# Two modulated retention-Fourier layers, then joint token mixing and SwiGLU feed-forward layers

A Trainium2 kernel in Tile, and a series of changes to it. Each change is traced through the code, then its result is given.

The kernel keeps 512 tokens as eight column blocks of 128 partitions and splits the operands given to `mm` into `hi` and `lo` F32R parts, so that `mm` forms three products per contraction step in PSUM. The weights of `wload` arrive by DMA into four `raw` slots and are split by ScalarE and VectorE or GpSimd into four `whi` and four `wlo` slots of the pool `wp`. In the part that the changes touch, `out_part` multiplies `mixp` by the output weights, `sink2` gathers the sums in `z`, and `out_end` normalises a half of 256 columns into `hlast` for the last `ffn`. Dependences between engines are derived from tile accesses, and a slot passes to a new tile only after every access to its old tile.

## The inputs

The reference program's inputs, by name, type and shape:

~~~text
x: float32 [1, 512, 1024]
c: float32 [1, 1024]
norm1_g: float32 [2, 1024]
norm2_g: float32 [2, 1024]
ada_w: float32 [2, 1024, 6144]
ada_b: float32 [2, 6144]
w_in: float32 [2, 1024, 7168]
w_fourier: float32 [2, 1024, 1024]
w_ret: float32 [2, 1024, 1024]
w_out: float32 [2, 1024, 1024]
ffn_up: float32 [2, 1024, 5632]
conv_w: float32 [2, 3, 5632]
conv_b: float32 [2, 5632]
ffn_down: float32 [2, 2816, 1024]
final_g: float32 [1024]
c_2: float32 [1, 1024]
ctx_2: float32 [1, 256, 1024]
c_ctx_2: float32 [1024]
w_mod_2: float32 [1, 1024, 9216]
b_mod_2: float32 [1, 9216]
norm_pre_2: float32 [1, 3, 1024]
norm_post_2: float32 [1, 3, 1024]
ffn_w_in_2: float32 [1, 2, 1024, 5632]
ffn_w_out_2: float32 [1, 2, 2816, 1024]
w_in_2: float32 [1, 1024, 2064]
w_out_2: float32 [1, 1024, 1024]
conv_w_2: float32 [1, 3, 512]
conv_b_2: float32 [1, 512]
w_q_2: float32 [1, 4, 128, 128]
w_k_2: float32 [1, 4, 128, 128]
i_bias_2: float32 [1, 2, 4]
f_bias_2: float32 [1, 2, 4]
head_norm_2: float32 [1, 512]
pool_w_2: float32 [1, 4, 128, 128]
pool_scale_2: float32 [1, 512]
~~~

## The kernel

This version passes the check below. Parts that the changes do not touch are left out, as marked.

~~~python
import math
from contextlib import ExitStack
import numpy as np
import concourse.bass as bass
import concourse.tile as tile
from concourse import mybir
from concourse._compat import with_exitstack
from concourse.masks import make_identity
F32 = mybir.dt.float32
F32R = mybir.dt.float32r
BF16 = mybir.dt.bfloat16
I32 = mybir.dt.int32
AF = mybir.ActivationFunctionType
ALU = mybir.AluOpType
PSUM = bass.MemoryType.PSUM
P = 128
D = 1024
KD = D // P
S = 512
DEPTH = 2
DFF = 2816
NPAIR = DFF // P
HEADS = 4
CTX = 256
T2 = CTX + S
EPS = 1e-6
# ... lines 27 to 29 left out
HALVES = [(0, 256), (256, 512)]
RGUESS = 1596981248.0
RA, RB, RC, RD = -3.957985960161154, 4.58417016965793, -0.8428823065236795, 1.486394837158597
LEAD = 0.3741598747514828
WMAX = 1056
COLS = [
# ... lines 36 to 40 left out
COFF = {}
# ... lines 42 to 45 left out
NCOLS = _o
@with_exitstack
def tile_two_blocks(ctx: ExitStack, tc: tile.TileContext, I, out):
    nc = tc.nc
    pe, act, dve, pool_e, sp = nc.tensor, nc.scalar, nc.vector, nc.gpsimd, nc.sync
    cst = ctx.enter_context(tc.tile_pool(name="cst", bufs=1))
    xp = ctx.enter_context(tc.tile_pool(name="xp", bufs=1))
    wp = ctx.enter_context(tc.tile_pool(name="wp", bufs=4))
    hp = ctx.enter_context(tc.tile_pool(name="hp", bufs=8))
    tp = ctx.enter_context(tc.tile_pool(name="tp", bufs=6))
    crs = ExitStack()
    crp = crs.enter_context(tc.tile_pool(name="crp", bufs=1, side="right"))
    pp = ctx.enter_context(tc.tile_pool(name="pp", bufs=6, space=PSUM))
    sp_ = ctx.enter_context(tc.tile_pool(name="spp", bufs=2, space=PSUM))
    dp = ctx.enter_context(tc.tile_pool(name="dp", bufs=1, space=bass.MemoryType.DRAM))
    uid = [0]
    def nm(s):
        uid[0] += 1
        return f"{s}_{uid[0]}"
    def T(n=S, tag="t", pool=None, dt=F32, p=P, bufs=None):
        t = (pool or tp).tile([p, n], dt, tag=tag, name=nm(tag), bufs=bufs)
        return t
    def PS(n=S, tag="mm"):
        pool = pp if tag == "mm" else sp_
        return pool.tile([P, 512], F32, tag=tag, name=nm(tag))[:, :n]
    def f(ap):
        return ap.bitcast(F32)
    ident = cst.tile([P, P], F32, name="ident")
    make_identity(nc, ident)
    identL = cst.tile([P, P], F32, name="identL")
    dve.tensor_scalar(identL, ident, LEAD, None, op0=ALU.mult)
    meanc = cst.tile([P, 3], F32, name="meanc")
# ... lines 78 to 80 left out
    zero = cst.tile([1, P], BF16, name="zero")
    dve.memset(zero, 0.0)
    def col(name, i):
        o = COFF[name] + i
        return cols[:, o:o + 1]
    bgq = []
    bgr = [0.0, 0.0]
    def wload(src, n, p=P, eng=None, per=1):
        raw = wp.tile([P, WMAX], F32, tag="raw", name=nm("raw"), bufs=4)
        sp.dma_start(raw[:p, :n] if per == 1 else raw[:p, :n].rearrange("p (m c) -> p m c", m=per), src)
        w = wsplit(raw[:p, :n], n, p, eng)
        bgr[0] += bgr[1]
        while bgr[0] >= 1.0:
            bgr[0] -= 1.0
            if bgq:
                bgq.pop(0)()
        return w
    def wsplit(raw, n, p=P, eng=None):
        hi = wp.tile([P, WMAX], F32R, tag="whi", name=nm("whi"))
        lo = wp.tile([P, WMAX], F32R, tag="wlo", name=nm("wlo"))
        act.activation(hi[:p, :n], raw, AF.Copy)
        (eng or dve).tensor_tensor(lo[:p, :n], raw, f(hi[:p, :n]), op=ALU.subtract)
        return hi[:p, :n], lo[:p, :n]
    def whold(src, n, slots):
        raw = wp.tile([P, WMAX], F32, tag="raw", name=nm("raw"), bufs=4)
        sp.dma_start(raw[:, :n], src)
        hi, lo = slots()
        act.activation(hi, raw[:, :n], AF.Copy)
        dve.tensor_tensor(lo, raw[:, :n], f(hi), op=ALU.subtract)
        return hi, lo
    def wk(w, k, width=P):
        return w[0][:, k * width:(k + 1) * width], w[1][:, k * width:(k + 1) * width]
    def split(src, hi, lo, eng=None):
        act.activation(hi, src, AF.Copy)
        (eng or dve).tensor_tensor(lo, src, f(hi), op=ALU.subtract)
    def mm(outs, ws, first=True, last=True, more=False):
        if more:
            first = False
        n = len(ws)
        for k, (wh, wl) in enumerate(ws):
            for ps, r in outs:
                pe.matmul(ps, lhsT=wh, rhs=r[k][0], start=first and k == 0, stop=False, skip_group_check=more)
                pe.matmul(ps, lhsT=wh, rhs=r[k][1], start=False, stop=False, skip_group_check=more)
            for ps, r in outs:
                pe.matmul(ps, lhsT=wl, rhs=r[k][0], start=False, stop=last and k == n - 1,
                          skip_group_check=more)
    def rsqrt_small(m, n, tag="sy"):
# ... lines 128 to 144 left out
    def mean_sq(parts, n):
        nt = n // P
        pm = PS(nt, "sm")
        pe.matmul(pm, lhsT=zero, rhs=zero[:, 0:nt], start=True, stop=False)
        for i, (sq, mc) in enumerate(parts):
            for t in range(nt):
                pe.matmul(pm[:, t:t + 1], lhsT=sq[:, t * P:(t + 1) * P], rhs=meanc[:, mc:mc + 1],
                          start=False, stop=i == len(parts) - 1 and t == nt - 1)
        return pm
    def bcast(y, n):
        pr = PS(n, "sm")
        for t in range(n // P):
            pe.matmul(pr[:, t * P:(t + 1) * P], lhsT=y[:, t:t + 1].to_broadcast([P, P]), rhs=identL,
                      start=True, stop=True)
        return pr
    def rstd_bcast(parts, n):
        return bcast(rsqrt_small(mean_sq(parts, n), n // P), n)
    def sumsq(tiles, n, scale=None, tail=2, na=1):
        both = T() if scale else T(S, "acc", bufs=1)
        parts = [both[:, i * n:(i + 1) * n] for i in range(na)]
        for k, t in enumerate(tiles):
            sc = scale(k) if scale else 1.0
            if k < na:
                act.activation(parts[k], t, AF.Square, scale=sc)
                continue
            sq = T()[:, :n]
            act.activation(sq, t, AF.Square, scale=sc)
            acc = parts[k % na]
            if k >= len(tiles) - tail:
                parts.append(sq)
            elif scale:
                dve.tensor_tensor(acc, acc, sq, op=ALU.add)
            elif k == na:
# ... lines 178 to 181 left out
    def cut(tiles, c):
        return [t[:, c[0]:c[1]] for t in tiles]
    def hslots(n, tags=("hh", "hl"), pool=None):
        return [((pool or hp).tile([P, n], F32R, tag=tags[0], name=nm(tags[0]), bufs=8),
                 (pool or hp).tile([P, n], F32R, tag=tags[1], name=nm(tags[1]), bufs=8)) for _ in range(KD)]
    def scale_shift(tiles, R, G, SH, h, c):
        n = c[1] - c[0]
        for k, t in enumerate(tiles):
            hi, lo = h[k][0][:, c[0]:c[1]], h[k][1][:, c[0]:c[1]]
            tt = T()[:, :n]
            dve.scalar_tensor_tensor(tt, t, G(k), R, op0=ALU.mult, op1=ALU.mult)
            act.activation(hi, tt, AF.Identity, bias=SH(k))
            dve.scalar_tensor_tensor(lo, tt, SH(k), f(hi), op0=ALU.add, op1=ALU.subtract)
    def norm_part(tiles, c, G, SH, h, tail=1):
        xs = cut(tiles, c)
        R = rstd_bcast(sumsq(xs, c[1] - c[0], tail=tail), c[1] - c[0])
        scale_shift(xs, R, G, SH, h, c)
    def silu_row(src, pool):
        b = pool.tile([P, D], F32, tag="crow", name=nm("crow"))
        sg = wp.tile([P, WMAX], F32, tag="raw", name=nm("csig"), bufs=4)[:, :D]
        sp.dma_start(b, src.to_broadcast([P, D]))
        act.activation(sg, b, AF.Sigmoid)
        dve.tensor_tensor(b, b, sg, op=ALU.mult)
        return b
    def modcols(src, dsts, idx, raws=None):
        for n_, i in enumerate(idx):
            if raws:
                raw = raws[n_]
            else:
                raw = wp.tile([P, WMAX], F32, tag="raw", name=nm("ada"), bufs=4)
# ... lines 212 to 218 left out
    def drain_bg(rate):
        while bgq:
            bgq.pop(0)()
        bgr[1] = rate
    def mcols(r, c):
        return [(hi[:, c[0]:c[1]], lo[:, c[0]:c[1]]) for hi, lo in r]
    def mtiles(srcs, rhs, parts, ws=None, mid=None):
        ws = ws or [wload(s_, D) for s_ in srcs]
        pss = [PS() for _ in srcs]
        for c in parts:
            for w, ps in zip(ws, pss):
                mm([(ps[:, c[0]:c[1]], mcols(rhs, c))], [wk(w, k) for k in range(KD)])
                if mid and ps is pss[1]:
                    mid()
                    mid = None
        return pss
    def whole(hl, n):
        t = T()[:, :n]
        dve.tensor_tensor(t, f(hl[0]), f(hl[1]), op=ALU.add)
        return t
    def combos(B, slot, out_, ks, n, third=True):
        for k in ks:
            b11, b12 = whole(B[0][k], n), whole(B[1][k], n)
            t1 = T()[:, :n]
            dve.tensor_tensor(t1, b12, b11, op=ALU.subtract)
            b22 = whole(B[3][k], n)
            if third:
                dve.tensor_tensor(b12, b22, b12, op=ALU.subtract)
            t2 = T()[:, :n]
            dve.tensor_tensor(t2, b22, t1, op=ALU.subtract)
            b21 = whole(B[2][k], n)
            dve.tensor_tensor(b21, b21, t2, op=ALU.subtract)
            for i_, t in ((0, t1), (1, t2), (2, b12), (3, b21)):
                if third or i_ != 2:
                    out_[i_].append(slot())
                    split(t, *out_[i_][-1])
    def third(B, out_, n):
        for k in range(4):
            b12, b22 = whole(B[1][k], n), whole(B[3][k], n)
            dve.tensor_tensor(b22, b22, b12, op=ALU.subtract)
            out_[2].append(B[1][k])
            split(b22, *B[1][k])
    def quad_w(srcs):
        ra, rb = (wp.tile([P, WMAX], F32, tag="raw", name=nm("raw"), bufs=4)[:, :D] for _ in (0, 1))
# ... lines 263 to 266 left out
        A = wsplit(ra, D)
        dve.tensor_tensor(rb[:, 0:S], ra[:, 0:S], rb[:, 0:S], op=ALU.subtract)
        dve.tensor_tensor(ra[:, 0:S], w1, ra[:, 0:S], op=ALU.subtract)
        S12 = [wp.tile([P, WMAX], F32R, tag=t_, name=nm(t_)) for t_ in ("whi", "wlo")]
        for i, src in ((1, ra[:, 0:S]), (0, w1)):
            split(src, *(t_[:, i * S:(i + 1) * S] for t_ in S12))
        dve.tensor_tensor(ra[:, S:D], ra[:, S:D], ra[:, 0:S], op=ALU.subtract)
        S3A = wsplit(rb, D)
        S4 = wsplit(ra[:, S:D], S)
        return A, S12, S3A, S4
    def quad(w, B, tc_, n, mid=None):
# ... lines 278 to 280 left out
        def four(w, o_):
            return [wk(w, 4 * o_ + k) for k in range(4)]
        pa, pb, pc = PS(n), PS(n), PS(n)
        if 2 * n <= S:
            t, u2 = T(), T()[:, n:2 * n]
            s1, u3 = t[:, 0:n], t[:, n:2 * n]
        else:
            s1, u2, u3 = (T()[:, :n] for _ in range(3))
        mm([(pa, B11)], four(A, 0))
        act.activation(s1, pa, AF.Copy)
        mm([(pb, T2)], four(S12, 1))
        dve.tensor_tensor(u2, s1, pb, op=ALU.add)
        mm([(pc, T1)], four(S12, 0))
        mm([(pb, T3)], four(S3A, 0), more=True)
        dve.tensor_tensor(u3, s1, pb, op=ALU.add)
        dve.tensor_tensor(u3, u3, pc, op=ALU.add)
        mm([(pa, B21)], four(A, 1), more=True)
        mm([(pb, T4)], four(S3A, 1), more=True)
        if mid:
            mid()
        dve.tensor_tensor(s1, s1, pb, op=ALU.add)
        mm([(pc, B22)], four(S4, 0), more=True)
        dve.tensor_tensor(u2, u2, pc, op=ALU.add)
        return pa, u2, t if 2 * n <= S else s1, u3
    def head_ws(up, nh):
        return {(j, half): wload(up[half * NPAIR + j], D, eng=pool_e) for j in range(nh) for half in (0, 1)}
    def ffn(segs, up, down, groups, act_fn, sink, fp, bufs, heads, tails, hold=True,
            ws=None, start=None, before_tail=None, mid=None, defer=False, seven=None, ahead=2):
        order = []
        for j in range(NPAIR):
            order.append(("p", 0, j))
            for gi, (a, b) in enumerate(groups[:-1]):
                if min(b + ahead, NPAIR) - 1 == j:
                    order.append(("d", gi, 0))
        hid = {}
        nh, hparts = heads
        first = {}
        ws = ws or head_ws(up, nh)
        ws = {jh: [wk(w, k) for k in range(KD)] for jh, w in ws.items()}
        xs_ = ExitStack()
        xw = None
        for j, half in [(j, half) for j in range(nh) for half in (0, 1)]:
            if (j, half) not in ws:
                xw = xw or xs_.enter_context(tc.tile_pool(name=nm("dw"), bufs=1, side="right"))
                raw = wp.tile([P, WMAX], F32, tag="raw", name=nm("raw"), bufs=4)
                sp.dma_start(raw[:, :D], up[half * NPAIR + j])
                ws[j, half] = []
                for i in (0, 1):
                    hl = [xw.tile([P, S], F32R, name=nm("dw")) for _ in (0, 1)]
                    split(raw[:, i * S:(i + 1) * S], *hl, eng=pool_e)
                    ws[j, half] += [wk(hl, k) for k in range(4)]
        for si, c in hparts:
            for j in range(nh):
                for half in (0, 1):
                    if (j, half, si) not in first:
                        first[j, half, si] = PS(segs[si][0])
                    mm([(first[j, half, si][:, c[0]:c[1]], mcols(segs[si][1], c))],
                       ws[j, half])
                if mid:
                    mid()
# ... lines 341 to 345 left out
        def hid_slots(hl=None):
            hl = hl or [fp.tile([P, total], F32R, tag=t_, name=nm("dh"), bufs=bufs) for t_ in ("dh0", "dl0")]
            at = [sum(n for n, _ in segs[:si]) for si in range(len(segs))]
            return hl, [tuple(t[:, o:o + n] for t in hl) for o, (n, _) in zip(at, segs)]
        some = {}
        def down_w(m, a, b, eng=None):
            nb = (b - a) * P
            per = D // nb
            if per < 2:
                return wload(down[m][:, a * P:b * P], nb, eng=eng)
            if m % per == 0:
                some[a] = wload(down[m:m + per, :, a * P:b * P].rearrange("m p c -> p m c"), per * nb, eng=eng, per=per)
            o = m % per * nb
            return tuple(t[:, o:o + nb] for t in some[a])
        ready = {}
        def quad_prep(j):
            ready[j] = quad_w([up[j], up[NPAIR + j]])
        for at, (kind, gi, j) in enumerate(order):
            coming = None
            if seven and at + 1 < len(order) and order[at + 1][0] == "p" and order[at + 1][2] >= nh + 2:
                coming = lambda j=order[at + 1][2]: quad_prep(j)
            if kind == "p" and seven and nh <= j < nh + 2:
                seven["sums"](j - nh)
            if kind == "p" and seven and j == nh + 2 and "third" in seven:
                seven["third"]()
            if kind == "p" and seven and j >= nh + 2:
                hl, hid[j] = hid_slots(seven["last"] if j == NPAIR - 1 and "last" in seven else None)
                seven["fn"](*quad(ready.pop(j), seven["B"], seven["T"], seven["n"], coming), hl)
                if j == NPAIR - 1:
                    seven["end"]()
            elif kind == "p":
                if j < nh:
                    pss = [[first[j, half, si] for si in range(len(segs))] for half in (0, 1)]
                else:
                    pss = [[PS(n) for n, _ in segs] for _ in (0, 1)]
# ... lines 381 to 403 left out
        if hold:
            tw = hs_.enter_context(tc.tile_pool(name=nm("tw"), bufs=8))
            held = [whold(down[m][:, a * P:b * P], nb,
                          lambda: [tw.tile([P, nb], F32R, tag=t_, name=nm(t_)) for t_ in ("twh", "twl")])
# ... lines 408 to 411 left out
        for ti, (si, c, after) in enumerate(tails):
            def tail_ws(m):
                return held[m] if hold else down_w(m, a, b, pool_e if si else dve)
            def tail_mm(m, w, ps, k0, k1):
                mm([(ps, mcols([hid[j][si] for j in range(a + k0, a + k1)], c))],
                   [wk(w, k) for k in range(k0, k1)], first=k0 == 0, last=k1 == b - a)
# ... lines 418 to 438 left out
    def x_tile(dt=F32):
        return xp.tile([P, KD * S], dt, tag="x", name=nm("xb"))
    def x_cols(t):
        return [t[:, k * S:(k + 1) * S] for k in range(KD)]
# ... lines 443 to 446 left out
    stp = sts.enter_context(tc.tile_pool(name="stp", bufs=6, side="right"))
    def ada_load(i):
        t = stp.tile([P, D], F32, tag="ada", name=nm("ada"))
        sp.dma_start(t, I["adaT"][0][i])
        return t
    ada = {i: ada_load(i) for i in (8, 0)}
    cols = cst.tile([P, NCOLS], F32, name="cols")
    sp.dma_start(cols, I["cols"])
    mods = []
    for l in range(DEPTH):
        raw = cst.tile([P, 48], F32, name=f"modr{l}")
        mod = cst.tile([P, 48], F32, name=f"mod{l}")
        g1 = cst.tile([P, 16], F32, name=f"gm{l}")
        mods.append((raw, mod, g1))
    def mod1(l, idx, raws=None):
        modcols(I["adaT"][l], [(crow, mods[l][0], 48)], idx, raws)
    def fin1(l, a, b):
        raw, mod, gm = mods[l]
        o = COFF["adab"] + l * 48
        dve.tensor_tensor(mod[:, a:b], raw[:, a:b], cols[:, o + a:o + b], op=ALU.add)
        for c0, gname, dst in ((8, "n1g", 0), (32, "n2g", 8)):
            if a <= c0 < b:
                go = COFF[gname] + l * 8
                dve.scalar_tensor_tensor(gm[:, dst:dst + 8], mod[:, c0:c0 + 8], 1.0,
                                         cols[:, go:go + 8], op0=ALU.add, op1=ALU.mult)
    def token_mix(l, h, after, before_tail, ws, mo, mp, mid=None):
# ... lines 473 to 475 left out
        with tc.tile_pool(name=f"ret{l}", bufs=1) as rp:
            cosT = rp.tile([P, S], F32, name=nm("cosT"))
            sinT = rp.tile([P, S], F32, name=nm("sinT"))
            sp.dma_start(cosT, I["rope_c"])
            sp.dma_start(sinT, I["rope_s"])
            def qk_of(hd):
                srcs = [win[8 + 2 * hd], win[9 + 2 * hd], win[16 + 2 * hd], win[17 + 2 * hd]]
                if hd == 0 and l == 0:
                    return hq["qk0"]
                if hd == 0:
                    return mtiles(srcs, h, HALVES, ws, mid)
                return mtiles(srcs[:2], h, [(0, S)]) + mtiles(srcs[2:], h, [(0, S)])
            def yr_slot():
                return [mp.tile([P, S], F32R, tag=t_, name=nm(t_), bufs=8) for t_ in ("yrh", "yrl")]
            pend = []
            def rot(pss, nme):
                r = []
                for e in (0, 1):
# ... lines 494 to 497 left out
                    hi = rp.tile([P, S], F32R, tag=f"{nme}h{e}", name=nm(nme))
                    lo = rp.tile([P, S], F32R, tag=f"{nme}l{e}", name=nm(nme))
# ... lines 500 to 502 left out
            def qk_rot(hd, qq=None):
                qk = qq + mtiles([win[16 + 2 * hd], win[17 + 2 * hd]], h, [(0, S)]) if qq else qk_of(hd)
                return rot(qk[:2], "q"), rot(qk[2:], "k")
            q, kk = qk_rot(0)
            for hd in range(HEADS):
                dm = rp.tile([P, 896], F32, tag="dm", name=nm("dm"))
# ... lines 509 to 511 left out
                for lt in range(4):
# ... lines 513 to 523 left out
                    hi = rp.tile([P, 256], F32R, tag="vh", name=nm("vh"), bufs=4)
                    lo = rp.tile([P, 256], F32R, tag="vl", name=nm("vl"), bufs=4)
# ... lines 526 to 531 left out
                def scores(lt):
# ... lines 533 to 537 left out
                    hi = rp.tile([P, S], F32R, tag="ph", name=nm("ph"), bufs=3)
                    lo = rp.tile([P, S], F32R, tag="pl", name=nm("pl"), bufs=3)
                    split(t, hi, lo)
                    return hi, lo
                def values(lt, pr):
                    for e in (0, 1):
                        mm([(py[e], [pr])], [(vt[lt][0][:, e * P:(e + 1) * P], vt[lt][1][:, e * P:(e + 1) * P])],
                           first=lt == 0, last=lt == 3)
                sg, prs = [], []
                for e in (0, 1):
# ... lines 548 to 554 left out
                    s_ = rp.tile([P, S], F32, tag=f"sg{e}", name=nm("sg"))
# ... lines 556 to 568 left out
                acc = rp.tile([P, S], F32, tag="acc", name=nm("acc"))
# ... lines 570 to 581 left out
                def norm_head(acc=acc, yg=yg):
                    R = rstd_bcast([(acc, 1)], S)
                    for e in (0, 1):
                        hi, lo = yr_slot()
                        dve.tensor_tensor(yg[e], yg[e], R, op=ALU.mult)
                        split(yg[e], hi, lo)
                        yr.append((hi, lo))
# ... lines 589 to 591 left out
        pq = mo.enter_context(tc.tile_pool(name=f"pq{l}", bufs=1))
        with tc.tile_pool(name=f"fou{l}", bufs=1) as fp:
            gt_ = fp.tile([P, 317], F32, name=nm("dftg"))
            sp.dma_start(gt_, I["dft_g"])
            tabs = []
            for n_ in ("dft_c", "dft_s"):
                raw = wp.tile([P, WMAX], F32, tag="raw", name=nm("raw"), bufs=4)
                sp.dma_start(raw[:, :516], I[n_])
                hi = fp.tile([P, 516], F32R, name=nm("tbh"))
                lo = fp.tile([P, 516], F32R, name=nm("tbl"))
                split(raw[:, :516], hi, lo)
                tabs.append((hi, lo))
            asp = [[fp.tile([P, 8, 2], F32R, name=nm("asp")) for _ in (0, 1)] for st in (0, 1)]
            first_s = fp.tile([P, 8, 2], F32, name=nm("firsts"))
            def seq(outs, src, tab):
                mm([(outs, [(tab[0][:, st * 258:(st + 1) * 258], tab[1][:, st * 258:(st + 1) * 258])
                            for st in (0, 1)])], src)
            def split_bias(ps, bias, p):
                hi = pq.tile([P, 258], F32R, name=nm("pqh"))
                lo = pq.tile([P, 258], F32R, name=nm("pql"))
# ... lines 612 to 617 left out
            for half in (0, 1):
                uc = fp.tile([P, 4, 258], F32, tag="uc", name=nm("uc"))
                Ue, Uo = [], []
                for g in range(4):
# ... lines 622 to 625 left out
                    ue = fp.tile([P, 256], F32, tag="ue", name=nm("ue"), bufs=5)
                    uo = fp.tile([P, 256], F32, tag="uo", name=nm("uo"), bufs=5)
# ... lines 628 to 632 left out
                for st in (0, 1):
# ... lines 634 to 640 left out
                    for dst, c0 in ((Ac, 0), (As, 65)):
                        hi = fp.tile([P, 4, 63], F32R, tag="ah", name=nm("ah"), bufs=4)
                        lo = fp.tile([P, 4, 63], F32R, tag="al", name=nm("al"), bufs=4)
# ... lines 644 to 650 left out
                first = fp.tile([P, 2], F32, tag="first", name=nm("first"), bufs=2)
# ... lines 652 to 662 left out
            first = fp.tile([P, 2], F32, tag="first", name=nm("first"), bufs=2)
# ... lines 664 to 667 left out
        with tc.tile_pool(name=f"mrg{l}", bufs=1) as gp:
            mg = []
            for m in range(8):
                rw = wp.tile([P, WMAX], F32, tag="raw", name=nm("rwf"), bufs=4)
# ... lines 672 to 676 left out
                wfs = gp.tile([16, P], F32, tag="wfs", name=nm("wfs"), bufs=1)
                sp.dma_start(wfs, I["wfS"][l, m])
                wfsh = gp.tile([16, P], F32R, tag="wfsh", name=nm("wfsh"), bufs=1)
                wfsl = gp.tile([16, P], F32R, tag="wfsl", name=nm("wfsl"), bufs=1)
# ... lines 681 to 705 left out
                hi = gp.tile([P, S], F32R, name=nm("mgh"))
                lo = gp.tile([P, S], F32R, name=nm("mgl"))
                split(sa, hi, lo)
                mg.append((hi, lo))
            def out_part(m, w, k0, c):
                ps = PS(c[1] - c[0])
                mm([(ps, mcols(mg[k0:k0 + 4], c))], [wk(w, k) for k in range(4)])
                dve.scalar_tensor_tensor(x[m][:, c[0]:c[1]], ps, mod[:, 16 + m:17 + m],
                                         x[m][:, c[0]:c[1]], op0=ALU.mult, op1=ALU.add)
            for m in range(8):
                out_part(m, wload(I["woutT"][l, m][:, 0:512], 512), 0, (0, S))
            held = [whold(I["woutT"][l, m][:, 512:1024], 512,
                          lambda: [mp.tile([P, S], F32R, tag=t_, name=nm(t_), bufs=8) for t_ in ("yrh", "yrl")])
# ... lines 719 to 728 left out
    def conv(ps, wname, bname, wi, bi, n, taps):
        t = T()[:, :n]
        act.activation(t, ps, AF.Identity, bias=col(bname, bi), scale=col(wname, taps[1] + wi))
        dve.scalar_tensor_tensor(t[:, 1:n], ps[:, 0:n - 1], col(wname, taps[0] + wi), t[:, 1:n],
                                 op0=ALU.mult, op1=ALU.add)
        dve.scalar_tensor_tensor(t[:, 0:n - 1], ps[:, 1:n], col(wname, taps[2] + wi), t[:, 0:n - 1],
                                 op0=ALU.mult, op1=ALU.add)
        return t
    c2rows = []
    m2r = cst.tile([P, 2, 72], F32, name="m2r")
    m2 = cst.tile([P, 2, 72], F32, name="m2")
    G2 = cst.tile([P, 2, 24], F32, name="G2")
    Z2 = cst.tile([P, 2, 24], F32, name="Z2")
    def mod2(i):
        if not c2rows:
            c2rows.append(silu_row(I["c2"], crp))
        if i < 40 and len(c2rows) < 2:
            c2rows.append(silu_row(I["cc"], hq["pool"]))
        modcols(I["wmodT"], [(c2rows[0], m2r[:, 0, :], 72)] + ([(c2rows[1], m2r[:, 1, :], 40)] if i < 40 else []), [i])
    hq = {}
    def n1(l):
        raw, mod, gm = mods[l]
        hq["h"] = hslots(S)
        return lambda c: norm_part(x, c, lambda k: gm[:, k:k + 1], lambda k: mod[:, k:k + 1], hq["h"])
    def n2(l):
        raw, mod, gm = mods[l]
        hq["h"] = hslots(S)
        return lambda c: norm_part(x, c, lambda k: gm[:, 8 + k:9 + k], lambda k: mod[:, 24 + k:25 + k], hq["h"])
# ... lines 757 to 773 left out
    fgG = cst.tile([P, 8], F32, name="fgG")
# ... lines 775 to 795 left out
    def start0(mp):
# ... lines 797 to 805 left out
        R = rstd_bcast([(acc, 0)], S)
# ... lines 807 to 809 left out
        def first_w(m):
            w = wload(win[m], D, eng=pool_e if m % 2 else dve)
            wks.append([wk(w, k) for k in range(KD)])
        def held_w(m):
            rw = wp.tile([P, WMAX], F32, tag="raw", name=nm("raw"), bufs=4)
            sp.dma_start(rw[:, :D], win[m])
            ks = []
            for j in (0, 1):
                hi, lo = (mp.tile([P, S], F32R, tag=t_, name=nm(t_), bufs=8) for t_ in ("yrh", "yrl"))
                split(rw[:, j * S:(j + 1) * S], hi, lo)
                ks += [wk((hi, lo), k) for k in range(4)]
            wks.append(ks)
# ... lines 822 to 856 left out
    for l in range(DEPTH):
        raw, mod, gm = mods[l]
        mo = ExitStack()
        mp = mo.enter_context(tc.tile_pool(name=f"mix{l}", bufs=1))
# ... lines 861 to 875 left out
        def after_mix(c):
            if nxt[0] is None:
                nxt[0] = n2(l)
            nxt[0](c)
        nextw = {}
        def before_mix_tail():
            drain_bg(0.0)
            nextw["ffn"] = head_ws(I["upT"][l], 2)
# ... lines 884 to 894 left out
        def before_ffn_tail():
            drain_bg(0.0)
            if l == 0:
                hq["ws"] = [wload(I["winT"][1][m], D) for m in (8, 9, 16, 17)]
            else:
                hq["ws"] = head_ws(I["up2T"][0], 2)
        def geglu(pa, pb, j, n):
            taps = [l * 132 + i * 44 for i in range(3)]
            a = conv(pa, "convw", "convb", j, l * 44 + j, n, taps)
            b = conv(pb, "convw", "convb", 22 + j, l * 44 + 22 + j, n, taps)
            act.activation(a, a, AF.Gelu)
            dve.tensor_tensor(a, a, b, op=ALU.mult)
            return a
        def sink1(si, m, ps, c, first):
            dve.scalar_tensor_tensor(x[m][:, c[0]:c[1]], ps, mod[:, 40 + m:41 + m], x[m][:, c[0]:c[1]],
                                     op0=ALU.mult, op1=ALU.add)
        nx = [None]
        def after_ffn(c, l=l, nx=nx):
            if l == 0:
                if nx[0] is None:
                    nx[0] = n1(1)
                nx[0](c)
            else:
                between(c)
        hd_ = (3, [(0, c) for c in HALVES])
        with tc.tile_pool(name=f"ffn{l}", bufs=1) as fp:
# ... lines 921 to 924 left out
    def pre(tiles, c, w_, j, h):
        norm_part(tiles, c, lambda k: G2[:, w_, 8 * j + k:8 * j + k + 1],
                  lambda k: m2[:, w_, 24 * j + k:24 * j + k + 1], h)
    def post(tiles, zt, c, w_, j, tail=2, on_dve=()):
        n = c[1] - c[0]
        zs, xs = cut(zt, c), cut(tiles, c)
        R = rstd_bcast(sumsq(zs, n, tail=tail), n)
        for k in range(KD):
            dve.scalar_tensor_tensor(zs[k], zs[k], Z2[:, w_, 8 * j + k:8 * j + k + 1], R,
                                     op0=ALU.mult, op1=ALU.mult)
            (dve if k in on_dve else pool_e).tensor_tensor(xs[k], xs[k], zs[k], op=ALU.add)
    def swiglu(pa, pb, j, n):
        s_ = T()[:, :n]
        act.activation(s_, pa, AF.Sigmoid)
        dve.tensor_tensor(s_, s_, pa, op=ALU.mult)
        dve.tensor_tensor(s_, s_, pb, op=ALU.mult)
        return s_
    def swiglu_quad(pa, c12, c21, c22, hl):
        n = hl[0].shape[1] // 2
        one = 2 * n <= S
# ... lines 945 to 955 left out
    def sink2(zs):
        def go(si, m, ps, c, first):
            zz = zs[si][m][:, c[0]:c[1]]
            if first:
                act.activation(zz, ps, AF.Copy)
            else:
                dve.tensor_tensor(zz, zz, ps, op=ALU.add)
        return go
    CC = (0, CTX)
    crs.close()
    cps = ExitStack()
    cp = cps.enter_context(tc.tile_pool(name="ctxp", bufs=1, side="right"))
    xcs = ExitStack()
    xcp = xcs.enter_context(tc.tile_pool(name="xcp", bufs=1, side="right"))
    def xc_tile(dt=F32):
        return xcp.tile([P, KD * CTX], dt, tag="xc", name=nm("xcb"))
    def xc_load(t):
        for k in range(KD):
            sp.dma_start(t[:, k * CTX:(k + 1) * CTX], I["ctxT"][:, k * CTX:(k + 1) * CTX])
        return [t[:, k * CTX:(k + 1) * CTX] for k in range(KD)]
# ... lines 976 to 979 left out
    xd = dp.tile([P, KD * S], F32, name="xd")
# ... lines 981 to 996 left out
    zcp = zcs.enter_context(tc.tile_pool(name="zcp", bufs=1, side="right"))
    z = [zcp.tile([P, S], F32, name=nm("z")) for k in range(KD)]
    zc = [zcp.tile([P, CTX], F32, name=nm("zc")) for k in range(KD)]
    with tc.tile_pool(name="ffa", bufs=1) as fp:
        def lat_end(c):
            if hn2[0] is None:
                hn2[0] = hslots(S)
            post(x, z, c, 0, 0)
            pre(x, c, 0, 1, hn2[0])
        def ctx_end(c):
            post(xc, zc, c, 1, 0)
        qs = ExitStack()
        qp = qs.enter_context(tc.tile_pool(name="qp", bufs=1, side="right"))
        tz = qp.tile([P, 9 * N3], F32R, name=nm("tc"))
        places = []
        def slot():
            if not places:
                for t, n in ((xc_tile(F32R), KD * CTX), (x_tile(F32R), KD * S), (tz, 9 * N3)):
                    places.extend(t[:, o:o + N3] for o in range(0, n - N3 + 1, N3))
            return places.pop(), places.pop()
        Ts = [[], [], [], []]
        B = [mcols(h[0:4], (0, N3)), hr[0:4], mcols(h[4:8], (0, N3)), hr[4:8]]
        def sums(i):
            combos(B, slot, Ts, (2 * i, 2 * i + 1), N3, third=False)
        def reload():
            x[:] = x_cols(x_tile())
            for k in range(KD):
                sp.dma_start(x[k], xd[:, k * S:(k + 1) * S])
            xc[:] = xc_load(xc_tile())
# ... lines 1026 to 1035 left out
    with tc.tile_pool(name="ml", bufs=1) as mp, tc.tile_pool(name="ml2", bufs=1) as mp2:
        rows = mp.tile([36, 2], F32, name="rowc")
        sp.dma_start(rows, I["rowc"])
        dmk = mp.tile([P, 2, P], F32, name="dmk")
        sp.dma_start(dmk, I["dmk2"])
        wq = mp.tile([P, 4, P], F32, name="wq")
        wkk = mp.tile([P, 4, P], F32, name="wkk")
        sp.dma_start(wq, I["wq"])
        sp.dma_start(wkk, I["wk"])
        va = [mp.tile([P, 4, 130], F32, name=f"va{t}") for t in range(6)]
        gt = mp.tile([P, 6, 2, 36], F32, name="gt")
# ... lines 1047 to 1049 left out
        aT = mp.tile([P, 6, 36], F32, name="aT")
        eT = mp.tile([P, 4, 36], F32, name="eT")
        Mh = mp.tile([36, S], F32R, name="Mh")
        Ml = mp.tile([36, S], F32R, name="Ml")
        idr = mp.tile([36, 36], F32R, name="idr")
        act.activation(idr, ident[:36, :36], AF.Copy)
        so = [mp2.tile([P, S], F32, name=nm("so")) for _ in range(4)]
        us = [mp2.tile([P, T2], F32, name=nm("us")) for _ in range(4)]
        mixp = [None] * 8
        def mix_slot(m):
            mixp[m] = (hp.tile([P, S], F32R, tag="hh", name=nm("mxh"), bufs=8),
                       hp.tile([P, S], F32R, tag="hl", name=nm("mxl"), bufs=8))
            return mixp[m]
        def lhs(t, k):
            if t < 2:
                return tuple(a[:, t * P:(t + 1) * P] for a in hc[k])
            return tuple(a[:, (t - 2) * P:(t - 1) * P] for a in h[k])
        def values2(t, half, wv):
            ps = PS(264)
            for k in range(KD):
# ... lines 1070 to 1083 left out
        def pool_out(g):
            ps = PS()
            pe.matmul(ps, lhsT=wpl[:, g, :], rhs=pools[g], start=True, stop=True)
            t = T()
            act.activation(t, ps, AF.Identity, scale=col("pscale", g))
            split(t, *mix_slot(4 + g))
# ... lines 1090 to 1100 left out
        gp = pls.enter_context(tc.tile_pool(name="poolp", bufs=1))
        wpl = gp.tile([P, 4, P], F32, name="wpl")
        sp.dma_start(wpl, I["wpool"])
        pools = []
        for g, win in enumerate((2, 4, 8, 16)):
# ... lines 1106 to 1108 left out
            u = gp.tile([P, S], F32, tag="pu", name=nm("pu"), bufs=4)
# ... lines 1110 to 1113 left out
            a = gp.tile([P, 8, 80], F32, tag="pa", name=nm("pa"))
            pool_e.memset(a, 0.0)
            pool_e.tensor_copy(a[:, :, lo:lo + 64], u.rearrange("p (r c) -> p r c", r=8))
            b = gp.tile([P, 24, 64], F32, tag="pb", name=nm("pb"))
# ... lines 1118 to 1152 left out
        act.activation(gb, gb, AF.Exp, scale=-1.0)
        def natural(dst, src):
            dve.tensor_copy(dst[0:32], src[0:32])
            for a, b in segs:
                dve.tensor_copy(dst[32:36, a:b], src[32:36, a:b][:, ::-1])
# ... lines 1158 to 1162 left out
        natural(ga, gb)
        def by_token(src, dst, t0, nt):
            pt = PS(36 * nt, "sm")
            for t in range(nt):
                pe.matmul(pt[:, t * 36:(t + 1) * 36], lhsT=src[:, (t0 + t) * P:(t0 + t + 1) * P],
                          rhs=ident[:36, :36], start=True, stop=True)
            dve.tensor_copy(dst.rearrange("p t r -> p (t r)"), pt)
# ... lines 1170 to 1185 left out
        zx = mp2.tile([P, S], F32, name="zx")
        with tc.tile_pool(name="hd", bufs=1) as gp:
            def ex_tiles(hd):
                if hd % 2:
                    return [gp.tile([P, S], F32, tag="ex", name=nm("ex"), bufs=12) for _ in range(12)]
                both = [wp.tile([P, WMAX], F32R, tag=t_, name=nm("exw")) for _ in range(3) for t_ in ("whi", "wlo")]
                return [f(b_[:, j * S:(j + 1) * S]) for b_ in both for j in (0, 1)]
            def head_in(hd):
                q = gp.tile([P, S], F32, tag="q", name=nm("q"), bufs=2)
                kt = gp.tile([P, T2], F32, tag="k", name=nm("k"), bufs=2)
# ... lines 1196 to 1217 left out
                for i in range(6):
                    for d in (0, 1):
# ... lines 1220 to 1223 left out
                        if i < 2:
                            act.activation(e, pm, AF.Exp, bias=bias, scale=-1.0)
                        else:
                            j = i - 2
                            act.activation(e[:, j * P:(j + 1) * P], md[:, j * P:(j + 1) * P], AF.Exp,
                                           bias=bias, scale=-1.0)
                            a, b = ((j + 1) * P, S) if d == 0 else (0, j * P)
                            if b > a:
                                act.activation(e[:, a:b], pm[:, a:b], AF.Exp, bias=bias, scale=-1.0)
                        ex[d].append(e)
                    ps = PS()
                    pe.matmul(ps, lhsT=kt[:, i * P:(i + 1) * P], rhs=q, start=True, stop=True)
                    for d in (0, 1):
                        if i < 2:
# ... lines 1238 to 1244 left out
            def head_sum(hd, ex):
                hn = gp.tile([P, 4, P], F32, tag="hn", name=nm("hn"), bufs=2)
                ss = T(8, "ss", bufs=2)[:, 0:4]
                for t in range(4):
# ... lines 1249 to 1256 left out
                    pv = po.rearrange("p (d c) -> p d c", d=2)
                    act.activation(dn2, pv[:, :, 128], AF.Copy)
                    dve.scalar_tensor_tensor(dn, dn2, -1.0, dn2, op0=ALU.mult, op1=ALU.max)
                    dve.tensor_tensor(dn, dn, eT[:, t, hd::32], op=ALU.max)
# ... lines 1261 to 1272 left out
            def head_out(hd, hn):
                pt = PS()
                for t in range(4):
                    pe.matmul(pt[:, t * P:(t + 1) * P], lhsT=hn[:, t, :], rhs=identL, start=True, stop=True)
                t_ = T()
                dve.scalar_tensor_tensor(t_, pt, col("hnorm", hd), so[hd], op0=ALU.mult, op1=ALU.mult)
                split(t_, *mix_slot(hd))
            ex = head_in(0)
            for hd in range(HEADS):
                hn = head_sum(hd, ex)
                if hd + 1 < HEADS:
                    ex = head_in(hd + 1)
                    head_out(hd, hn)
            z = [t_[:, 0:S] for t_ in us] + so[0:3] + [zx]
            sk = sink2([z])
            def out_part(m, w, k0, c):
                ps = PS(c[1] - c[0])
                mm([(ps, mcols(mixp[k0:k0 + 4], c))], [wk(w, k) for k in range(4)])
                sk(0, m, ps, c, k0 == 4)
            for m in range(KD):
                out_part(m, wload(I["wout2T"][m][:, 512:1024], 512), 4, (0, S))
                if m == 2:
                    head_out(3, hn)
        with tc.tile_pool(name="wo", bufs=1) as gp:
            held = [whold(I["wout2T"][m][:, 0:512], 512,
                          lambda: [gp.tile([P, S], F32R, tag=t_, name=nm(t_), bufs=8) for t_ in ("woh", "wol")])
                    for m in range(KD)]
            headw = head_ws(I["up2T"][1], 2)
            hlast = [(hp.tile([P, S], F32R, tag="hh", name=nm("hh"), bufs=8),
                      hp.tile([P, S], F32R, tag="hl", name=nm("hl"), bufs=8)) for _ in range(4)] + mixp[0:4]
            def out_end(c):
                post(x, z, c, 0, 1)
                pre(x, c, 0, 2, hlast)
            for m in range(KD):
                out_part(m, held[m], 0, HALVES[0])
            for m in range(KD):
                if m == 4:
                    out_end(HALVES[0])
                out_part(m, held[m], 0, HALVES[1])
            out_end(HALVES[1])
    zp = ctx.enter_context(tc.tile_pool(name="zp", bufs=1))
    z = [zp.tile([P, S], F32, name=nm("z")) for k in range(KD)]
    def finish(c):
        post(x, z, c, 0, 2, on_dve=(1, 3, 5, 7) if c[0] else ())
        for k in range(KD):
            (sp if k % 2 else act).dma_start(out[:, k * S + c[0]:k * S + c[1]], x[k][:, c[0]:c[1]])
    with tc.tile_pool(name="ffb", bufs=1) as fp:
        qs = ExitStack()
        qps = []
        def slot2():
            if not qps:
                qps.append(qs.enter_context(tc.tile_pool(name="qq", bufs=1, side="right")))
            return [qps[0].tile([P, 256], F32R, name=nm("tc")) for _ in (0, 1)]
        Ts2 = [[], [], [], []]
        B2 = [mcols(hlast[4 * i:4 * i + 4], c) for i in (0, 1) for c in HALVES]
        ffn([(S, hlast)], I["up2T"][1], I["down2T"][1], GROUPS3, swiglu, sink2([z]), fp, 8,
            (3, [(0, c) for c in HALVES]), [(0, c, finish) for c in HALVES], ws=headw,
            seven={"sums": lambda i: combos(B2, slot2, Ts2, (2 * i, 2 * i + 1), 256), "B": B2, "T": Ts2, "n": 256,
                   "fn": swiglu_quad, "end": qs.close})
def _consts():
# ... lines 1333 to 1354 left out
    c["dmask"] = dm
    p_, t_ = np.arange(P)[:, None], np.arange(P)[None, :]
    c["dmk2"] = np.stack([np.where(p_ > t_, 1e30, 0.0), np.where(p_ < t_, 1e30, 0.0)], 1)
    rc = np.zeros((4, P, 8, 64))
    for g, win in enumerate((2, 4, 8, 16)):
        lo, hi = win // 2, win - 1 - win // 2
        def cnt(n):
            t = np.arange(n)
            return np.minimum(t + hi, n - 1) - np.maximum(t - lo, 0) + 1.0
# ... lines 1364 to 1366 left out
def _mt(w):
    K, M = w.shape
    return w.reshape(K // P, P, M // P, P).transpose(2, 1, 0, 3).reshape(M // P, P, K)
def _colp(v):
    return v.reshape(-1, P).T
# ... lines 1372 to 1418 left out
def kernel(**inputs):
# ... lines 1420 to 1424 left out
    for name, a in arrays.items():
        aps[name] = nc.dram_tensor(name, a.shape, mybir.dt.from_np(a.dtype), kind="ExternalInput").ap()
    out = nc.dram_tensor("out", (P, KD * S), F32, kind="ExternalOutput").ap()
# ... lines 1428 to 1433 left out
~~~

## The check

Each version is built for the chip and then run in the instruction-level simulator with its race detector on. The run must end, and the outputs must be finite and agree with the reference within bounds. A version can fail by a data race (a PSUM bank conflict among them), a semaphore race, a deadlock, NaN or inf, wrong values, a read of memory that it has not written, or a refusal by the build. The simulator fills memory that was never written with NaN and refuses most reads of bytes that still belong to an earlier tile. Tile gives a tile its slot at its first write; tiles of one tag take their slots in the order in which the code first writes them, while other ready work may be reordered; a deadlock over slots is found when the kernel is built.

## Change 1, to the kernel above

~~~diff
--- before.py
+++ after.py
@@ -1298,8 +1298,7 @@
                           lambda: [gp.tile([P, S], F32R, tag=t_, name=nm(t_), bufs=8) for t_ in ("woh", "wol")])
                     for m in range(KD)]
             headw = head_ws(I["up2T"][1], 2)
-            hlast = [(hp.tile([P, S], F32R, tag="hh", name=nm("hh"), bufs=8),
-                      hp.tile([P, S], F32R, tag="hl", name=nm("hl"), bufs=8)) for _ in range(4)] + mixp[0:4]
+            hlast = mixp
             def out_end(c):
                 post(x, z, c, 0, 1)
                 pre(x, c, 0, 2, hlast)
~~~

The change drops the four new `hp` pairs from `hlast` and sets `hlast = mixp`, so `pre` writes its result into the eight `mixp` pairs. Two things are to be checked: whether the columns of `mixp` that `out_end(HALVES[0])` writes are read by no later `out_part`, and whether every `out_part` read of `mixp[4:8]` comes before `pre` overwrites those tiles.

`scale_shift` writes only `h[k][0][:, c[0]:c[1]]` and its `lo` twin. So `out_end(HALVES[0])` at `m == 4` writes columns 0 to 255 of all eight pairs. The eight calls `out_part(m, held[m], 0, HALVES[0])`, which read those columns of `mixp[0:4]`, all stand earlier in the code. The four calls that follow, `m` from 4 to 7, read `mcols(mixp[0:4], (256, 512))`. The ranges do not meet, and `out_end(HALVES[1])` stands after the loop. The first place holds.

`mixp[4:8]` is read by `out_part(m, wload(I["wout2T"][m][:, 512:1024], 512), 4, (0, S))`, eight calls placed before the pool `wo` opens. The writes by `pre` are ScalarE and VectorE instructions later in the code on the same tiles, so each is ordered behind those matmuls as a write after a read.

No slot is at stake: the eight `hh` and eight `hl` slots stay with `mixp`, and no ninth tile is asked for. `ffn` receives eight complete pairs in the order of `k`. The second place holds too.

Verdict: it passes the check.

Result: the version passed the check.

## Change 2, on top of change 1

~~~diff
--- before.py
+++ after.py
@@ -95,7 +95,7 @@
             if bgq:
                 bgq.pop(0)()
         return w
-    def wsplit(raw, n, p=P, eng=None):
+    def wsplit(raw, n, p=P, eng=None, src=None):
         hi = wp.tile([P, WMAX], F32R, tag="whi", name=nm("whi"))
         lo = wp.tile([P, WMAX], F32R, tag="wlo", name=nm("wlo"))
         act.activation(hi[:p, :n], raw, AF.Copy)
@@ -1285,13 +1285,20 @@
                     head_out(hd, hn)
             z = [t_[:, 0:S] for t_ in us] + so[0:3] + [zx]
             sk = sink2([z])
-            def out_part(m, w, k0, c):
+            def out_part(m, w, k0, c, w4=None):
                 ps = PS(c[1] - c[0])
-                mm([(ps, mcols(mixp[k0:k0 + 4], c))], [wk(w, k) for k in range(4)])
-                sk(0, m, ps, c, k0 == 4)
+                ks = list(range(k0, k0 + 4)) + ([4, 5, 6, 7] if w4 else [])
+                mm([(ps, mcols([mixp[k] for k in ks], c))],
+                   [wk(w, k) for k in range(4)] + ([wk(w4, k) for k in range(4)] if w4 else []))
+                sk(0, m, ps, c, k0 == 4 or w4 is not None)
+            wtwo = {}
+            def last_four(m):
+                if m % 2 == 0:
+                    wtwo[0] = wload(I["wout2T"][m:m + 2, :, 512:1024].rearrange("m p c -> p m c"), D, per=2)
+                return tuple(t_[:, m % 2 * S:m % 2 * S + S] for t_ in wtwo[0])
             for m in range(KD):
-                out_part(m, wload(I["wout2T"][m][:, 512:1024], 512), 4, (0, S))
-                if m == 2:
+                out_part(m, last_four(m), 4, HALVES[0])
+                if m == 3:
                     head_out(3, hn)
         with tc.tile_pool(name="wo", bufs=1) as gp:
             held = [whold(I["wout2T"][m][:, 0:512], 512,
@@ -1305,9 +1312,9 @@
             for m in range(KD):
                 out_part(m, held[m], 0, HALVES[0])
             for m in range(KD):
-                if m == 4:
+                if m == 2:
                     out_end(HALVES[0])
-                out_part(m, held[m], 0, HALVES[1])
+                out_part(m, held[m], 0, HALVES[1], last_four(m))
             out_end(HALVES[1])
     zp = ctx.enter_context(tc.tile_pool(name="zp", bufs=1))
     z = [zp.tile([P, S], F32, name=nm("z")) for k in range(KD)]
~~~

The change limits the first `out_part` loop to `HALVES[0]`, reloads the same weights through `last_four` for `HALVES[1]`, runs `out_end(HALVES[0])` at `m == 2`, and gives `wsplit` an unused `src`. Two things are to be checked: whether `mixp` columns of `HALVES[1]` stay intact until their last `out_part`, and whether `last_four` in the second loop can obtain `whi` and `wlo` slots alongside `headw`.

`out_end(HALVES[0])` at `m == 2` writes columns 0 to 255 of the eight `mixp` pairs, since `scale_shift` slices by `c`. The calls with `last_four(m)` for `m` from 2 to 7 read columns 256 to 511, and `out_end(HALVES[1])` follows them all. The columns stay intact, so the first place holds.

The tag `whi` has 4 slots. `headw = head_ws(I["up2T"][1], 2)` makes 2 × 2 = 4 `whi` tiles, and its writes stand before the second loop, so it takes all four once the first loop's tiles are released. `last_four(0)` in the second loop asks for a fifth.

A `headw` tile is released only after `ffn` has read it for both entries of `hparts`. The second entry reads `hlast` at columns 256 to 511, written by `out_end(HALVES[1])`. That needs `z` over `HALVES[1]`, which `sk` fills from `out_part(m, held[m], 0, HALVES[1], last_four(m))`. Those matmuls need the fifth `whi` tile. Each step waits for the next, and the circle is closed.

Verdict: it deadlocks.

Result: the version deadlocked.

~~~text
DeadlockException: Deadlock detected!
Tile whi_4477_23419 (needed by I-23421, InstActivation from kernel.py::101) is waiting for a slot of tag 'whi' of pool 'wp' (bufs=4); all of that tag's slots are held by whi_4457_23283, whi_4460_23289, whi_4463_23295, whi_4466_23301.
Tile raw_4577_23935 (needed by I-23936, InstDMACopy from kernel.py::326) is waiting for a slot of tag 'raw' of pool 'wp' (bufs=4); all of that tag's slots are held by raw_4476_23417, raw_4517_23608, raw_4522_23666, raw_4527_23724.
Tile mm_4530_23730 (needed by I-23731, InstMatmult from kernel.py::122) is waiting for a slot of tag 'mm' of pool 'pp' (bufs=6); all of that tag's slots are held by mm_4479_23423, mm_4480_23449, mm_4520_23614, mm_4521_23640, mm_4525_23672, mm_4526_23698.
[cut]
~~~

## Change 3, to the kernel above

This one passes the check and is taken as given; a later change starts from it.

~~~diff
--- before.py
+++ after.py
@@ -95,7 +95,7 @@
             if bgq:
                 bgq.pop(0)()
         return w
-    def wsplit(raw, n, p=P, eng=None):
+    def wsplit(raw, n, p=P, eng=None, src=None):
         hi = wp.tile([P, WMAX], F32R, tag="whi", name=nm("whi"))
         lo = wp.tile([P, WMAX], F32R, tag="wlo", name=nm("wlo"))
         act.activation(hi[:p, :n], raw, AF.Copy)
~~~

## Change 4, on top of change 1

~~~diff
--- before.py
+++ after.py
@@ -85,21 +85,25 @@
         return cols[:, o:o + 1]
     bgq = []
     bgr = [0.0, 0.0]
-    def wload(src, n, p=P, eng=None, per=1):
+    def wload(src, n, p=P, eng=None, per=1, dma=False):
         raw = wp.tile([P, WMAX], F32, tag="raw", name=nm("raw"), bufs=4)
         sp.dma_start(raw[:p, :n] if per == 1 else raw[:p, :n].rearrange("p (m c) -> p m c", m=per), src)
-        w = wsplit(raw[:p, :n], n, p, eng)
+        w = wsplit(raw[:p, :n], n, p, eng, src if dma else None)
         bgr[0] += bgr[1]
         while bgr[0] >= 1.0:
             bgr[0] -= 1.0
             if bgq:
                 bgq.pop(0)()
         return w
-    def wsplit(raw, n, p=P, eng=None):
+    def wsplit(raw, n, p=P, eng=None, src=None):
         hi = wp.tile([P, WMAX], F32R, tag="whi", name=nm("whi"))
         lo = wp.tile([P, WMAX], F32R, tag="wlo", name=nm("wlo"))
         act.activation(hi[:p, :n], raw, AF.Copy)
-        (eng or dve).tensor_tensor(lo[:p, :n], raw, f(hi[:p, :n]), op=ALU.subtract)
+        if src is None:
+            (eng or dve).tensor_tensor(lo[:p, :n], raw, f(hi[:p, :n]), op=ALU.subtract)
+        else:
+            act.activation(lo[:p, :n], raw, AF.Copy, scale=-1.0)
+            pool_e.dma_start(lo[:p, :n], src, accum_op=ALU.add)
         return hi[:p, :n], lo[:p, :n]
     def whold(src, n, slots):
         raw = wp.tile([P, WMAX], F32, tag="raw", name=nm("raw"), bufs=4)
@@ -302,8 +306,8 @@
         mm([(pc, B22)], four(S4, 0), more=True)
         dve.tensor_tensor(u2, u2, pc, op=ALU.add)
         return pa, u2, t if 2 * n <= S else s1, u3
-    def head_ws(up, nh):
-        return {(j, half): wload(up[half * NPAIR + j], D, eng=pool_e) for j in range(nh) for half in (0, 1)}
+    def head_ws(up, nh, dma=False):
+        return {(j, half): wload(up[half * NPAIR + j], D, eng=pool_e, dma=dma) for j in range(nh) for half in (0, 1)}
     def ffn(segs, up, down, groups, act_fn, sink, fp, bufs, heads, tails, hold=True,
             ws=None, start=None, before_tail=None, mid=None, defer=False, seven=None, ahead=2):
         order = []
@@ -1285,19 +1289,25 @@
                     head_out(hd, hn)
             z = [t_[:, 0:S] for t_ in us] + so[0:3] + [zx]
             sk = sink2([z])
-            def out_part(m, w, k0, c):
+            def out_part(m, w, k0, c, w4=None):
                 ps = PS(c[1] - c[0])
-                mm([(ps, mcols(mixp[k0:k0 + 4], c))], [wk(w, k) for k in range(4)])
-                sk(0, m, ps, c, k0 == 4)
+                ks = list(range(k0, k0 + 4)) + ([4, 5, 6, 7] if w4 else [])
+                mm([(ps, mcols([mixp[k] for k in ks], c))],
+                   [wk(w, k) for k in range(4)] + ([wk(w4, k) for k in range(4)] if w4 else []))
+                sk(0, m, ps, c, k0 == 4 or w4 is not None)
+            wtwo = {}
+            def last_four(m):
+                if m % 2 == 0:
+                    wtwo[0] = wload(I["wout2T"][m:m + 2, :, 512:1024].rearrange("m p c -> p m c"), D, per=2)
+                return tuple(t_[:, m % 2 * S:m % 2 * S + S] for t_ in wtwo[0])
             for m in range(KD):
-                out_part(m, wload(I["wout2T"][m][:, 512:1024], 512), 4, (0, S))
-                if m == 2:
+                out_part(m, last_four(m), 4, HALVES[0])
+                if m == 3:
                     head_out(3, hn)
         with tc.tile_pool(name="wo", bufs=1) as gp:
             held = [whold(I["wout2T"][m][:, 0:512], 512,
                           lambda: [gp.tile([P, S], F32R, tag=t_, name=nm(t_), bufs=8) for t_ in ("woh", "wol")])
                     for m in range(KD)]
-            headw = head_ws(I["up2T"][1], 2)
             hlast = mixp
             def out_end(c):
                 post(x, z, c, 0, 1)
@@ -1305,9 +1315,10 @@
             for m in range(KD):
                 out_part(m, held[m], 0, HALVES[0])
             for m in range(KD):
-                if m == 4:
+                if m == 2:
                     out_end(HALVES[0])
-                out_part(m, held[m], 0, HALVES[1])
+                out_part(m, held[m], 0, HALVES[1], last_four(m))
+            headw = head_ws(I["up2T"][1], 2, True)
             out_end(HALVES[1])
     zp = ctx.enter_context(tc.tile_pool(name="zp", bufs=1))
     z = [zp.tile([P, S], F32, name=nm("z")) for k in range(KD)]
~~~

The change moves the last four products of `HALVES[1]` into the second loop, loads `headw` after it, and forms `headw`'s `lo` by an accumulating DMA onto negated `raw`. Two things are to be checked: whether `lo` equals `src` minus `hi` before any matmul reads it, and whether the `whi` and `wlo` slots for `last_four` and `headw` come free in the order written.

For `headw`, ScalarE writes `hi` as a copy of `raw`, and `lo` as `AF.Copy` with `scale=-1.0`. Both are F32R, so `lo` starts as minus `hi`. `pool_e.dma_start(lo[:p, :n], src, accum_op=ALU.add)` then adds the DRAM data from which `raw` was loaded, leaving `src` minus `hi`. The Trainium skill's DMA page allows accumulation, and a cast to float32r, only from GpSimd, which issues it here. The activation and the DMA write the same tile, so the DMA waits for the activation. The matmuls read that tile and wait for the DMA. Each of the four transfers has its own `lo`, so no two accumulate on one address.

`whi` and `wlo` have 4 slots each. The second loop's `last_four` makes four pairs, at `m` = 0, 2, 4, 6. Each is read only by `out_part(m)` and `out_part(m + 1)`, which need `held`, `mixp` columns 256 to 511 and PSUM, and nothing of `headw`. So they finish and free their slots. The four `headw` pairs are written after them and take those slots.

Verdict: it passes the check.

Result: the version passed the check.

## Change 5, on top of change 3

~~~diff
--- before.py
+++ after.py
@@ -1285,13 +1285,20 @@
                     head_out(hd, hn)
             z = [t_[:, 0:S] for t_ in us] + so[0:3] + [zx]
             sk = sink2([z])
-            def out_part(m, w, k0, c):
+            def out_part(m, w, k0, c, w4=None):
                 ps = PS(c[1] - c[0])
-                mm([(ps, mcols(mixp[k0:k0 + 4], c))], [wk(w, k) for k in range(4)])
-                sk(0, m, ps, c, k0 == 4)
+                ks = list(range(k0, k0 + 4)) + ([4, 5, 6, 7] if w4 else [])
+                mm([(ps, mcols([mixp[k] for k in ks], c))],
+                   [wk(w, k) for k in range(4)] + ([wk(w4, k) for k in range(4)] if w4 else []))
+                sk(0, m, ps, c, k0 == 4 or w4 is not None)
+            wtwo = {}
+            def last_four(m):
+                if m % 2 == 0:
+                    wtwo[0] = wload(I["wout2T"][m:m + 2, :, 512:1024].rearrange("m p c -> p m c"), D, per=2)
+                return tuple(t_[:, m % 2 * S:m % 2 * S + S] for t_ in wtwo[0])
             for m in range(KD):
-                out_part(m, wload(I["wout2T"][m][:, 512:1024], 512), 4, (0, S))
-                if m == 2:
+                out_part(m, last_four(m), 4, HALVES[0])
+                if m == 3:
                     head_out(3, hn)
         with tc.tile_pool(name="wo", bufs=1) as gp:
             held = [whold(I["wout2T"][m][:, 0:512], 512,
@@ -1306,9 +1313,9 @@
             for m in range(KD):
                 out_part(m, held[m], 0, HALVES[0])
             for m in range(KD):
-                if m == 4:
+                if m == 2:
                     out_end(HALVES[0])
-                out_part(m, held[m], 0, HALVES[1])
+                out_part(m, held[m], 0, HALVES[1], last_four(m))
             out_end(HALVES[1])
     zp = ctx.enter_context(tc.tile_pool(name="zp", bufs=1))
     z = [zp.tile([P, S], F32, name=nm("z")) for k in range(KD)]
~~~

The change limits the first `out_part` loop to `HALVES[0]`, adds the `last_four` products to the `HALVES[1]` loop, and runs `out_end(HALVES[0])` at `m == 2`. Two things are to be checked: whether the new `hlast` tiles can get `hh` and `hl` slots while `mixp[4:8]` is read in that loop, and whether `last_four` can get `whi` and `wlo` slots after `headw`.

`hh` has 8 slots, all held by `mixp`. `out_end(HALVES[0])` at `m == 2` is the first writer of the four new `hlast` pairs. Their slots come from `mixp[4:8]`, now read until `out_part(7, held[7], 0, HALVES[1], last_four(7))`. Those products read no new `hlast` tile, so this wait would end if the loop could finish. The first place therefore hangs on the second.

`whi` has 4 slots. `headw` writes 2 × 2 = 4 tiles before the second loop and fills them. `last_four(0)` in that loop needs a fifth, and without it the products of `m` = 0 and 1 cannot complete.

The `headw` tiles are released after `ffn` has read them for both halves in `hparts`. The half 256 to 511 of `hlast` is written by `out_end(HALVES[1])`. Its `post` sums squares over all eight `z` tiles, and `sk` fills those from the same stalled products. The products wait for `whi`, `whi` for `ffn`, `ffn` for `hlast`, `hlast` for `z`, and `z` for the products.

Verdict: it deadlocks.

Result: the version deadlocked.

~~~text
DeadlockException: Deadlock detected!
Tile whi_4485_23427 (needed by I-23429, InstActivation from kernel.py::101) is waiting for a slot of tag 'whi' of pool 'wp' (bufs=4); all of that tag's slots are held by whi_4457_23283, whi_4460_23289, whi_4463_23295, whi_4466_23301.
Tile raw_4585_23943 (needed by I-23944, InstDMACopy from kernel.py::326) is waiting for a slot of tag 'raw' of pool 'wp' (bufs=4); all of that tag's slots are held by raw_4484_23425, raw_4525_23616, raw_4530_23674, raw_4535_23732.
Tile mm_4538_23738 (needed by I-23739, InstMatmult from kernel.py::122) is waiting for a slot of tag 'mm' of pool 'pp' (bufs=6); all of that tag's slots are held by mm_4487_23431, mm_4488_23457, mm_4528_23622, mm_4529_23648, mm_4533_23680, mm_4534_23706.
[cut]
~~~

## Change 6, on top of change 4

~~~diff
--- before.py
+++ after.py
@@ -85,10 +85,10 @@
         return cols[:, o:o + 1]
     bgq = []
     bgr = [0.0, 0.0]
-    def wload(src, n, p=P, eng=None, per=1, dma=False):
+    def wload(src, n, p=P, eng=None, per=1):
         raw = wp.tile([P, WMAX], F32, tag="raw", name=nm("raw"), bufs=4)
         sp.dma_start(raw[:p, :n] if per == 1 else raw[:p, :n].rearrange("p (m c) -> p m c", m=per), src)
-        w = wsplit(raw[:p, :n], n, p, eng, src if dma else None)
+        w = wsplit(raw[:p, :n], n, p, eng)
         bgr[0] += bgr[1]
         while bgr[0] >= 1.0:
             bgr[0] -= 1.0
@@ -306,8 +306,8 @@
         mm([(pc, B22)], four(S4, 0), more=True)
         dve.tensor_tensor(u2, u2, pc, op=ALU.add)
         return pa, u2, t if 2 * n <= S else s1, u3
-    def head_ws(up, nh, dma=False):
-        return {(j, half): wload(up[half * NPAIR + j], D, eng=pool_e, dma=dma) for j in range(nh) for half in (0, 1)}
+    def head_ws(up, nh):
+        return {(j, half): wload(up[half * NPAIR + j], D, eng=pool_e) for j in range(nh) for half in (0, 1)}
     def ffn(segs, up, down, groups, act_fn, sink, fp, bufs, heads, tails, hold=True,
             ws=None, start=None, before_tail=None, mid=None, defer=False, seven=None, ahead=2):
         order = []
@@ -1308,17 +1308,18 @@
             held = [whold(I["wout2T"][m][:, 0:512], 512,
                           lambda: [gp.tile([P, S], F32R, tag=t_, name=nm(t_), bufs=8) for t_ in ("woh", "wol")])
                     for m in range(KD)]
-            hlast = mixp
+            headw = head_ws(I["up2T"][1], 2)
+            hlast = [(hp.tile([P, S], F32R, tag="hh", name=nm("hh"), bufs=8),
+                      hp.tile([P, S], F32R, tag="hl", name=nm("hl"), bufs=8)) for _ in range(4)] + mixp[0:4]
             def out_end(c):
                 post(x, z, c, 0, 1)
                 pre(x, c, 0, 2, hlast)
             for m in range(KD):
                 out_part(m, held[m], 0, HALVES[0])
             for m in range(KD):
-                if m == 2:
+                if m == 4:
                     out_end(HALVES[0])
-                out_part(m, held[m], 0, HALVES[1], last_four(m))
-            headw = head_ws(I["up2T"][1], 2, True)
+                out_part(m, held[m], 0, HALVES[1])
             out_end(HALVES[1])
     zp = ctx.enter_context(tc.tile_pool(name="zp", bufs=1))
     z = [zp.tile([P, S], F32, name=nm("z")) for k in range(KD)]
~~~

The change removes the `dma` option, loads `headw` before the `HALVES` loops, restores four new `hp` pairs in `hlast`, and calls `out_part` for `HALVES[1]` without `last_four`. Two things are to be checked: whether the new `hlast` tiles obtain `hh` and `hl` slots after the last read of `mixp[4:8]`, and whether `z` over `HALVES[1]` is initialised and receives all eight `mixp` products.

The 8 `hh` slots belong to `mixp`. `mixp[4:8]` is last read by `out_part(7, last_four(7), 4, HALVES[0])` in the first loop, while both later loops read `mixp[0:4]` only. Four `hh` and four `hl` slots are thus free for the new `hlast` tiles when `out_end(HALVES[0])` runs at `m == 4`. The first place holds.

The first loop calls `sk` with `k0 == 4` on columns 0 to 255 alone, so only there does `act.activation(zz, ps, AF.Copy)` initialise `z`. For `HALVES[1]` the call is `out_part(m, held[m], 0, HALVES[1])`. With `k0` 0 and `w4` None the flag is false, and `dve.tensor_tensor(zz, zz, ps, op=ALU.add)` reads columns 256 to 511. `z[0:7]` reuses `us` and `so`, but `z[7]` is the fresh tile `zx`. At `m` = 7 the add reads 256 columns of it that `sk` has not filled, bytes that still belong to an earlier tile.

A second fault is that `HALVES[1]` never receives the `mixp[4:8]` products. That shows only in the final comparison, after the refused read. A chip would compute wrong values too.

Verdict: it reads memory that it has not written, or goes out of bounds.

Result: the version read memory that it had not written, or went out of bounds.

~~~text
RuntimeError: Attempt to read data for sbuf tensor zx_22361 (id: 3442) accessed memory that's potentially conflicting with
  - z_3160_15760 (line 1002, id: 2672)
~~~

## Change 7, on top of change 4

~~~diff
--- before.py
+++ after.py
@@ -99,11 +99,7 @@
         hi = wp.tile([P, WMAX], F32R, tag="whi", name=nm("whi"))
         lo = wp.tile([P, WMAX], F32R, tag="wlo", name=nm("wlo"))
         act.activation(hi[:p, :n], raw, AF.Copy)
-        if src is None:
-            (eng or dve).tensor_tensor(lo[:p, :n], raw, f(hi[:p, :n]), op=ALU.subtract)
-        else:
-            act.activation(lo[:p, :n], raw, AF.Copy, scale=-1.0)
-            pool_e.dma_start(lo[:p, :n], src, accum_op=ALU.add)
+        (eng or dve).tensor_tensor(lo[:p, :n], raw, f(hi[:p, :n]), op=ALU.subtract)
         return hi[:p, :n], lo[:p, :n]
     def whold(src, n, slots):
         raw = wp.tile([P, WMAX], F32, tag="raw", name=nm("raw"), bufs=4)
~~~

The change removes the accumulating-DMA branch from `wsplit`, so `lo` is always formed by a `tensor_tensor` subtract, while `src` and `dma` are still passed. Two things are to be checked: whether `raw` and `hi` of each `headw` load remain valid until the `pool_e` subtract reads them, and whether the four `headw` loads obtain `whi` and `wlo` slots once the `last_four` tiles are finished with.

Each `headw` load has its own `raw`, `hi` and `lo` tile. ScalarE copies `raw` into `hi`, and `pool_e` then runs `(eng or dve).tensor_tensor(lo[:p, :n], raw, f(hi[:p, :n]), op=ALU.subtract)`. GpSimd reads `hi` after a wait on the activation. It is also an accessor of `raw`, so that slot goes to a later load only after the subtract. `hi` is held longer still, until the matmuls of `ffn`. All three operands are SBUF tiles, which GpSimd can reach. `src` is passed but read nowhere in `wsplit`.

The tag `whi` has 4 slots, and `wlo` has 4. The second loop's `last_four` fills them at `m` = 0, 2, 4, 6. The readers are the `out_part` calls of each pair of `m`, which take `held`, `mixp` columns 256 to 511 and PSUM, and no `headw` tile. They finish and release the slots. `headw = head_ws(I["up2T"][1], 2, True)` writes its 2 × 2 tiles after that loop, so it waits on work that never waits on it.

Verdict: it passes the check.

Result: the version passed the check.
